# A change to a kernel

A Trainium2 kernel in raw Bass. Each change is traced through the code before it is run; then its result is given, and at the end why.

## The inputs

From the reference program:

~~~python
D_MODEL = 2048
BATCH = 1
SEQ = 512
DEPTH = 1
GRID_W = 64
CTX_LEN = 256
MLA_HEADS = 8
MLA_NOPE = 128
MLA_ROPE = 64
MLA_QK_DIM = MLA_NOPE + MLA_ROPE
MLA_V = 128
MLA_Q_RANK = 512
MLA_KV_RANK = 256
NA_HEADS = 8
NA_HEAD_DIM = 128
NA_KH = 8
NA_KW = 16
MLA_OUT = MLA_HEADS * MLA_V
NA_WIDTH = NA_HEADS * NA_HEAD_DIM
MIX_WIDTH = MLA_OUT + NA_WIDTH
IN_MLA = MLA_Q_RANK + MLA_KV_RANK + MLA_ROPE
IN_WIDTH = IN_MLA + 3 * NA_WIDTH
N_EXPERTS = 16
EC_CAPACITY_FACTOR = 2
D_EXPERT = 1024
ROPE_THETA = 10000.0
EPS = 1e-6
Q_BLOCK = 128
N_MOD = 6
MLA_SCALE = MLA_QK_DIM ** -0.5
NA_SCALE = NA_HEAD_DIM ** -0.5
kernel_name = "hybrid_mla_natten_ec_moe_dit"
_drawn_inputs = setup_inputs
def setup_inputs(seed: int = 0) -> dict:
    key = jax.random.key(seed)
    ks = jax.random.split(key, 32)
    f32 = jnp.float32
    D = D_MODEL
    def nrm(k, shape, scale):
        return jax.random.normal(k, shape, f32) * scale
    def gain(k, shape):
        return 1.0 + 0.02 * jax.random.normal(k, shape, f32)
    return {
        "x": nrm(ks[0], (BATCH, SEQ, D), 1.0),
        "c": nrm(ks[1], (BATCH, D), 1.0),
        "ctx": nrm(ks[2], (BATCH, CTX_LEN, D), 1.0),
        "c_ctx": nrm(ks[3], (D,), 1.0),
        "w_mod": nrm(ks[4], (DEPTH, D, N_MOD * D), 0.5 * D ** -0.5),
        "b_mod": nrm(ks[5], (DEPTH, N_MOD * D), 0.01),
        "g_norm1": gain(ks[6], (DEPTH, D)),
        "w_in": nrm(ks[7], (DEPTH, D, IN_WIDTH), D ** -0.5),
        "g_qa": gain(ks[8], (DEPTH, MLA_Q_RANK)),
        "w_qb": nrm(ks[9], (DEPTH, MLA_Q_RANK, MLA_HEADS * MLA_QK_DIM), MLA_Q_RANK ** -0.5),
        "g_kva": gain(ks[10], (DEPTH, MLA_KV_RANK)),
        "w_kvb": nrm(ks[11], (DEPTH, MLA_KV_RANK, MLA_HEADS * (MLA_NOPE + MLA_V)), MLA_KV_RANK ** -0.5),
        "g_q_mla": gain(ks[12], (DEPTH, MLA_QK_DIM)),
        "g_k_mla": gain(ks[13], (DEPTH, MLA_QK_DIM)),
        "g_q_na": gain(ks[14], (DEPTH, NA_HEAD_DIM)),
        "g_k_na": gain(ks[15], (DEPTH, NA_HEAD_DIM)),
        "rpb_na": nrm(ks[16], (DEPTH, NA_HEADS, 2 * NA_KH - 1, 2 * NA_KW - 1), 0.1),
        "g_out_mla": gain(ks[17], (DEPTH, MLA_OUT)),
        "g_out_na": gain(ks[18], (DEPTH, NA_WIDTH)),
        "w_out": nrm(ks[19], (DEPTH, MIX_WIDTH, D), MIX_WIDTH ** -0.5),
        "g_norm2": gain(ks[20], (DEPTH, D)),
        "w_router": nrm(ks[21], (DEPTH, D, N_EXPERTS), D ** -0.5),
        "w_gate": nrm(ks[22], (DEPTH, N_EXPERTS, D, D_EXPERT), D ** -0.5),
        "w_up": nrm(ks[23], (DEPTH, N_EXPERTS, D, D_EXPERT), D ** -0.5),
        "w_down": nrm(ks[24], (DEPTH, N_EXPERTS, D_EXPERT, D), D_EXPERT ** -0.5),
    }
def setup_inputs(seed=0):
    import zlib
    import numpy as np
    out = dict(_drawn_inputs(seed))
    spreads = {}
    factors = {'b_mod': 3.359,
     'g_norm1': 8.0,
     'g_qa': 8.0,
     'g_kva': 8.0,
     'g_q_mla': 8.0,
     'g_k_mla': 8.0,
     'g_q_na': 8.0,
     'g_k_na': 8.0,
     'rpb_na': 8.0,
     'g_out_mla': 8.0,
     'g_out_na': 8.0,
     'g_norm2': 8.0}
    for name, (base, spread) in spreads.items():
        noise = np.random.default_rng([zlib.crc32(name.encode()), seed]).standard_normal(out[name].shape)
        drawn = base * np.exp(spread * noise) if base else spread * noise
        out[name] = __import__('jax').numpy.asarray(drawn.astype(out[name].dtype))
    for name, factor in factors.items():
        out[name] = (out[name] * factor).astype(out[name].dtype)
    return out
~~~

## The kernel

This version passes the check below. Parts that the changes do not touch are left out, as marked.

~~~python
from contextlib import ExitStack
import numpy as np
import concourse.bass as bass
from concourse import mybir
F32 = mybir.dt.float32
F32R = mybir.dt.float32r
U32 = mybir.dt.uint32
ALU = mybir.AluOpType
ACT = mybir.ActivationFunctionType
AX = mybir.AxisListType
P = 128
D = 2048
# ... lines 13 to 16 left out
LT = SEQ // P
# ... lines 18 to 20 left out
HEADS = 8
# ... lines 22 to 38 left out
NB = 512
MODB = D // NB
# ... lines 41 to 65 left out
UNITS = 2 * LT
# ... lines 67 to 150 left out
def attention_plan():
    plan = []
    for h in range(HEADS):
        g = h + 1
        proj_a, proj_b, turns_at = (FIRST_A, FIRST_B, FIRST_TURNS) if h == 0 else (PROJ_A, PROJ_B, TURNS)
        for u in range(UNITS):
# ... lines 157 to 167 left out
            plan += [("prep_turn", g, i) for i in turns if len(turns) == 1]
            if g < HEADS and u in proj_b:
                plan.append(("proj", g, proj_b[u]))
            if g == HEADS:
                plan.append(("early", u // EARLY, u % EARLY))
            if n >= 1:
                plan.append(("turn", (n - 1) // UNITS, (n - 1) % UNITS))
            plan.append(("exp", h, u))
            if g < HEADS and u < 2:
                plan.append((("wkv_hi", "wkv_lo")[u], g, 0))
            plan += [("prep_turn", g, i) for i in turns[1:]]
            if n >= 2:
                plan.append(("out_turn", (n - 2) // UNITS, (n - 2) % UNITS))
            if g in NA_PASSES and u in NA_SPLIT:
                plan.append(("na_split", g, NA_SPLIT[u]))
            at = n - UNITS * 6 - SPLITS
            if 0 <= at <= SPLITS:
                plan += [("split_lo", 0, at - 1)] * (at > 0) + [("split_hi", 0, at)] * (at < SPLITS)
    h, last = HEADS - 1, UNITS - 1
    rest = [("early", n // EARLY, n % EARLY) for n in range(UNITS, 2 * EARLY)]
    plan += [("mix_low", h, last - 2), ("pv", h, last - 1)] + rest[0:2]
    plan += [("turn", h, last), ("out_turn", h, last - 1)] + rest[2:4]
    plan += [("pv", h, last), ("mix_low", h, last - 1)] + rest[4:]
    return plan + [("out_turn", h, last), ("mix_low", h, last)] + [(kind, 1, c) for c in range(SPLITS // 2) for kind in ("split_hi", "split_lo")]
PLAN = attention_plan()
def first_prep(s):
    at = s - BLOCK_AT[5]
    if at < 0:
        return []
    steps = []
    if at in (2, 3):
        steps.append((("ckv_hi", "ckv_lo")[at - 2], 0, 0))
    if at in (4, 5):
        steps.append((("wkv_hi", "wkv_lo")[at - 4], 0, 0))
    if at % 2 == 0 and at // 2 < PREP:
        steps.append(("proj", 0, at // 2))
    i = (at - 3) // 2
    if at >= 3 and at % 2 == 1 and i < PREP:
        steps += [("norm", 0, i)] * (i >= LT) + [("prep_turn", 0, i)]
    return steps
def out_depth(b):
    return KD // 2 if b < MODB else KD // 4
def out_unit(b, i):
    return 2 * b + i // 4 if b < MODB else b + MODB
def out_row(b, i):
    return i if b < MODB else HEADS + (b // MODB - 1) * (HEADS // 2) + i
LAST_TILES = [(2, 0), (2, 1), (3, 0), (2, 2), (3, 1), (2, 3), (3, 2), (3, 3)]
FINAL = [(nb, tile) for nb in range(MODB - 2) for tile in range(LT)] + LAST_TILES
ENDS = [(b, tile) for b in range(2 * MODB) for tile in range(LT)] + [(2 * MODB + nb, tile) for nb, tile in FINAL]
N_OUT = len(ENDS)
def end_of(b, tile):
    return ENDS.index((b, tile))
def final_of(nb, tile):
    return FINAL.index((nb, tile))
def out_steps():
    steps = [(0, 0, EARLY, 8), (0, 1, EARLY, 8), (0, 2, 0, 4), (0, 3, 0, 4), (0, 2, 4, 8), (0, 3, 4, 8)]
    steps += [(b, tile, 4 * c, 4 * c + 4) for b in range(1, MODB) for c in range(2) for tile in range(LT)]
    return steps + [(b, tile, 0, 4) for b in range(MODB, 3 * MODB - 2) for tile in range(LT)]
def out_plan():
    plan, due = [], []
    for at, (b, tile, lo, hi) in enumerate(out_steps()):
        plan.append(("project", b, tile, lo, hi))
        u = out_unit(b, lo)
        if b and tile < 2:
            plan.append(("split", u + 1, tile, 0, 0))
        elif u == 2 * OUT_BLOCKS - 3:
            plan.append(("split", u + 2, tile - 2, 0, 0))
        if b >= 2 * MODB:
            due += [(at + 1, "x1_turn", b - 2 * MODB, tile, 0, 0), (at + 2, "route", b - 2 * MODB, tile, 0, 0)]
        plan += [d[1:] for d in due if d[0] == at]
# ... lines 238 to 247 stand in the diff
            plan += after.get(2 * i + half, [])
    return plan
OUT_PLAN = out_plan()
class Arena:
    def __init__(self, tensor):
        self.tensor = tensor
    def take(self, at, *dims):
        at = int(at)
        n = int(np.prod(dims))
        flat = self.tensor[:, at:at + n]
        if len(dims) == 1:
            return flat
        names = "abc"[:len(dims)]
        sizes = dict(zip(names[1:], dims[1:]))
        return flat.rearrange(f"p ({' '.join(names)}) -> p {' '.join(names)}", **sizes)
def build_layer(nc, t, out):
    ctx = ExitStack()
    with ctx:
        def sb(name, shape, dt=F32):
            return ctx.enter_context(nc.sbuf_tensor(name, shape, dt))
        def ps(name, shape):
            return ctx.enter_context(nc.psum_tensor(name, shape, F32))
        def sem(name):
            return ctx.enter_context(nc.semaphore(name))
        def dram(name, shape):
            return nc.dram_tensor(name, shape, F32, kind="Internal").ap()
        modrow_d = dram("modrow_d", (1, D))
        qT_d = dram("qT_d", (HEADS, NA_D, SEQ))
        kT_d = dram("kT_d", (HEADS, NA_D, TOK))
        v_d = dram("v_d", (TOK, NA_W))
        x1_d = [dram(f"x1_d{i}", (SEQ, HALF)) for i in range(2)]
        K = 256
        arena = Arena(sb("arena", [P, ARENA_KB * K]))
        arena_at = nc.sbuf_base - 4 * ARENA_KB * K
        def own(name, at, *dims, dt=F32R):
            return nc.alloc_sbuf_tensor_at(name, [P, *dims], dt, offset=arena_at + 4 * int(at))[:]
        xT = own("xT", 0, KD, TOK, dt=F32)
        h_lo = own("h_lo", 0, KD, TOK)
        h_hi = own("h_hi", 48 * K, KD, TOK)
        mod_a = [arena.take((96 + 8 * i) * K, KQ, NB) for i in range(MOD_RING)]
        sq = [own(f"sq{i}", (168.5 + 3 * i) * K, TOK, dt=F32) for i in range(2)]
        sqsum, rowsum = own("sqsum", 174.5 * K, TOK, dt=F32), arena.take(177.5 * K, TOK)
        diag = [arena.take(180.5 * K + i * P, P) for i in range(2)]
        moda_sum = arena.take(184.5 * K, NB)
        rstd_b = own("rstd_b", 190.5 * K, TOK, dt=F32)
        mod_b = [arena.take(a * K, KQ, NB) for a in (96, 104, 199.5)]
        modacc = [arena.take((112 + 2 * i) * K, NB) for i in range(2)] + [arena.take((193.5 + 2 * i) * K, NB) for i in range(3)]
        junk_b = arena.take(116 * K, NB)
        cqT = arena.take(120 * K, Q_RANK // P, SEQ)
        ckvT = arena.take(128 * K, KV_RANK // P, TOK)
        ckv_lo = own("ckv_lo", 128 * K, KV_RANK // P, TOK)
        ckv_hi = own("ckv_hi", 199.5 * K, KV_RANK // P, TOK)
        kpe_rot = arena.take(134 * K, AT, ROPE)
        norm_q = [arena.take((135.5 + 2 * i) * K, Q_RANK) for i in range(2)]
        norm_kv = [arena.take((139.5 + i) * K, KV_RANK) for i in range(2)]
        na_nrm = [arena.take((135.5 + 2 * i) * K, 4, NA_D) for i in range(2)]
        w_raw = [own(f"wr{i}", (144.5 + 8 * i) * K, KQ * NB, dt=F32) for i in range(3)]
        w_lo = [own(f"wl{i}", (144.5 + 8 * i) * K, KQ * NB) for i in range(3)]
        w_hi = [own(f"wh{i}", (168.5 + 8 * i) * K, KQ * NB) for i in range(2)]
        stage = [arena.take((184.5 + 2 * i) * K, NB) for i in range(3)]
        mix_0 = own("mix_0", 0, 2, HEADS, SEQ)
        mix_1 = own("mix_1", 32 * K, 2, 2, HEADS // 2, SEQ)
        mix_hi, mix_lo = ([mix_0[:, i, k, :] for k in range(HEADS)] + [mix_1[:, k // (HEADS // 2), i, k % (HEADS // 2), :] for k in range(HEADS)]
                          for i in range(2))
        wo_raw = [own(f"wor{i}", (64 + 16 * i) * K, KD // 4, NB, dt=F32) for i in range(3)]
        wo_lo = [own(f"wol{i}", (64 + 16 * i) * K, KD // 4, NB) for i in range(3)]
        wo_hi = [own(f"woh{i}", (72 + 16 * i) * K, KD // 4, NB) for i in range(3)]
        m_at = (96 * K, 144.5 * K)
        m_qT = [arena.take(a, SEQ) for a in m_at]
        q_hi = [own(f"q_hi{i}", a, SEQ) for i, a in enumerate(m_at)]
# ... lines 318 to 435 left out
        MJ = ps("MJ", [P, 512])
        TR = ps("TR", [P, 512])
# ... lines 438 to 486 left out
        y_full, y_free, x1_add = sem("y_full"), sem("y_free"), sem("x1_add")
        route_set, few_full, few_set = sem("route_set"), sem("few_full"), sem("few_set")
        xt_full, xt_free, lg_part, lg_take, lg_full = (sem(n) for n in ("xt_full", "xt_free", "lg_part", "lg_take", "lg_full"))
# ... lines 490 to 538 left out
        def x1_block(nb, tile):
            return x1_d[nb // 2][tile * P:(tile + 1) * P, nb % 2 * NB:nb % 2 * NB + NB]
# ... lines 541 to 557 left out
        def _(sp):
# ... lines 559 to 610 left out
            def load_w_out(u):
                nb, group, c = (u // 2, 0, u % 2) if u < 2 * MODB else (u % MODB, 1, u // MODB - 2)
# ... lines 613 to 615 left out
                sp.dma_start(wo_raw[u % 3], t["w_out"][nb, group][:, part].rearrange("p (k n) -> p k n", n=NB)).then_inc(wr_in[u % 3], 16)
# ... lines 617 to 665 left out
            def store_x1(nb, u):
                cols = slice(nb * NB, (nb + 1) * NB)
                sp.wait_ge(x1_add, end_of(2 * MODB + nb, LT - 1) + 1)
                sp.wait_ge(wr_in[u % 3], wo_count(u))
                for tile in range(LT):
                    sp.dma_start(x1_block(nb, tile), x1[:, tile, cols]).then_inc(x1_out, 16)
# ... lines 672 to 683 left out
            sp.wait_ge(y_full, end_of(3 * MODB - 3, LT - 1) + 1)
            moe_load(1)
            store_x1(1, 2 * OUT_BLOCKS - 1)
            sp.wait_ge(y_full, end_of(3 * MODB - 2, LT - 1) + 1)
# ... lines 688 to 692 left out
            sp.wait_ge(x1_add, N_OUT)
# ... lines 694 to 711 left out
        def _(pe):
# ... lines 713 to 730 left out
            def three_passes(dst, k, tile, w, j, n, first, last):
# ... lines 732 to 735 left out
                return pe.matmul(dst, h_lo[:, k, rows], w_hi[w % 2][:, cols], start=False, stop=last)
# ... lines 737 to 947 left out
            def project(p, tile, steps):
                n, depth = end_of(p, tile), out_depth(p)
# ... lines 950 to 975 left out
                    project(0, h, (i,))
                elif kind == "proj":
                    project_prep(h, i)
                elif kind == "prep_turn":
                    turn_prep(h, i)
                elif kind == "scores":
                    scores(h, i)
                elif kind == "turn":
                    turn_probs(h, i)
                elif kind == "pv":
                    attend(h, i)
                elif kind == "out_turn":
                    turn_out(h, i)
            def turn_x1(nb, tile):
                r = final_of(nb, tile)
                pe.wait_ge(x1_add, end_of(2 * MODB + nb, tile) + 1)
                if r:
                    pe.wait_ge(xt_free, r)
                else:
                    pe.wait_ge(y_free, 2)
                for i in range(4):
                    k = 4 * nb + i
                    mm = pe.transpose(TR[:, i * P:(i + 1) * P], x1[:, tile, k * P:(k + 1) * P], ident[:])
                mm.then_inc(xt_full, 1)
            def route(nb, tile):
                r = final_of(nb, tile)
                pe.wait_ge(xt_free, r + 1)
                if r == 0:
                    pe.wait_ge(few_set, 2)
                for i in range(4):
                    k = 4 * nb + i
                    mm = pe.matmul(MJ[32 * i:32 * i + N_EXP, tile * P:(tile + 1) * P], w_route[:, k, :], x1T[r % 2][:, i, :],
                                   start=(r == 0), stop=(nb == MODB - 1), skip_group_check=True)
                mm.then_inc(lg_part, 1)
            def join_logits(tile):
                pe.wait_ge(lg_take, tile + 1)
                pe.wait_ge(y_free, N_OUT - 8)
                if tile >= 2:
                    pe.wait_ge(lg_step, 3 * (tile - 2) + 1)
                    pe.wait_ge(at_free, tile - 1)
                pe.matmul(LOGITS[tile % 2], lgT[:, tile % 2, :], sel[:], start=True, stop=True).then_inc(lg_full, 1)
            def keep_clock(n):
                for i in range(n):
                    pe.matmul(TM[:, NB:NB + P], ident[:], ones[:], start=True, stop=True)
            def shift_part():
                pe.wait_ge(router_in, 32)
                pe.wait_ge(route_set, 2)
                pe.wait_ge(y_free, 1)
                for k in range(KD):
                    mm = pe.matmul(MJ[0:1, 128:128 + N_EXP], shift2[:, k:k + 1], w_router[:, k, :], start=(k == 0), stop=(k == KD - 1))
                mm.then_inc(few_full, 1)
            def spread_shift():
                pe.wait_ge(few_set, 1)
                pe.matmul(MJ[:, 160:160 + N_EXP], ones[0:1, :], lbrow[:], start=True, stop=True).then_inc(few_full, 1)
            def turn_aff(tile):
                pe.wait_ge(lg_aff, tile + 1)
                pe.wait_ge(y_free, N_OUT - 8)
                if tile >= 2:
                    pe.wait_ge(at_free, tile - 1)
                pe.transpose(AFF[tile % 2][0:N_EXP, 0:P], probs_r[:, tile, 0:N_EXP], ident[:]).then_inc(at_full, 1)
            for kind, a, tile, lo, hi in OUT_PLAN:
                if kind == "project":
                    project(a, tile, range(lo, hi))
                    if (a, tile, lo) == (1, 0, 0):
                        shift_part()
                    if (a, tile, lo) == (1, 1, 0):
                        spread_shift()
                elif kind == "soft":
                    join_logits(tile)
                elif kind == "aff":
                    turn_aff(tile)
# ... lines 1047 to 1053 stand in the diff
                        keep_clock(2)
                    route(a, tile)
            def spread_lead(tile):
                pe.wait_ge(few_set, LEAD_FROM + tile + 1)
                if tile == 0:
                    pe.wait_ge(y_free, N_OUT)
                for e in range(2):
                    mm = pe.transpose(LEAD[e][:, tile * P:(tile + 1) * P], lead_p[:, tile, e:e + 1].broadcast_to([P, P]), ident[:])
                mm.then_inc(few_full, 1)
            def turn_picked():
                pe.wait_ge(few_set, REST_FROM + 1)
                for tile in range(LT):
                    mm = pe.transpose(SN[:, tile * N_EXP:(tile + 1) * N_EXP], picked[:, tile * P:(tile + 1) * P], ident[0:N_EXP, 0:N_EXP])
                mm.then_inc(few_full, 1)
            def count_picked():
                pe.wait_ge(few_set, REST_FROM + 2)
                flat = picked_t[:].rearrange("p a b -> p (a b)")
                for i in range(LT):
                    mm = pe.matmul(TN[:, i * N_EXP:LT * N_EXP], ones[:] if i else tri[:], flat[:, 0:(LT - i) * N_EXP],
                                   start=(i == 0), stop=(i == LT - 1))
                mm.then_inc(few_full, 1)
            join_logits(LT - 1)
            spread_lead(0)
            spread_lead(1)
            turn_aff(LT - 2)
            spread_lead(2)
            keep_clock(4)
            spread_lead(3)
            turn_aff(LT - 1)
            keep_clock(28)
            def gather_first(k):
                if k == 0:
                    pe.wait_ge(member_set, 1)
                if k in (0, 4):
                    pe.wait_ge(x1_scaled, LT * (k // 4 + 1))
                if k >= 2:
                    pe.wait_ge(xt2_free, k - 1)
                if k >= KD // 2:
                    if k == KD // 2:
                        pe.wait_ge(rows_set, 1)
                    at = (k - KD // 2) * P
                    pe.transpose((TR, MJ)[k % 2][:, 0:P], rows_0[:, at:at + P], ident[:]).then_inc(xt2_full, 1)
                    return
                for tile in range(LT):
                    mm = pe.matmul((TR, MJ)[k % 2][:, 0:P], x1[:, tile, k * P:(k + 1) * P], member[:, tile, :],
                                   start=(tile == 0), stop=(tile == LT - 1))
                mm.then_inc(xt2_full, 1)
            def gather(pair, q):
                if q == 0:
                    if pair == 2:
                        pe.wait_ge(x1_scaled, LT * MODB)
                    pe.wait_ge(member_set, pair + 2)
                    pe.wait_ge(pay_set, 2 * pair)
                if q == 1:
                    pe.wait_ge(mt_set, pair)
                pe.wait_ge(xt2_free, 16 * pair + max(4 * (q - 1), 0))
                dst = (TR, MJ)[q % 2]
                if pair == 1:
                    if q == 0:
                        pe.wait_ge(rows_set, 2)
                    for i in range(4):
                        k = 4 * q + i
                        mm = pe.transpose(dst[:, i * P:(i + 1) * P], rows_1[:, k * P:(k + 1) * P], ident[:])
                    mm.then_inc(xt2_full, 1)
                    return
                for i in range(4):
                    k = 4 * q + i
                    for tile in range(LT):
                        mm = pe.matmul(dst[:, i * P:(i + 1) * P], x1[:, tile, k * P:(k + 1) * P], member[:, tile, :],
                                       start=(tile == 0), stop=(tile == LT - 1))
# ... lines 1124 to 1255 left out
        def _(sc):
# ... lines 1257 to 1286 left out
            def squares(n):
# ... lines 1288 to 1299 left out
                else:
                    for i in range(4):
                        last = sc.activation(junk_b[:, i * P:(i + 1) * P], bank(n)[:, i * P:(i + 1) * P], ACT.Square,
                                             accum_out=n_ss[:, 4 * (n % 2) + i:4 * (n % 2) + i + 1])
                    last.then_inc(ss_done, 1)
# ... lines 1305 to 1312 left out
            def turned(n):
                sc.wait_ge(tq_full, n + 1)
                if n < LT:
                    for i in range(4):
                        last = sc.activation(cqT[:, i, n * P:(n + 1) * P], TR[:, i * P:(i + 1) * P], ACT.Copy, scale=gqa[:, i:i + 1])
                    last.then_inc(tq_free, 1)
                elif n < Q_ACC:
                    tile = n - LT
                    for i in range(2):
                        last = sc.activation(ckvT[:, i, tile * P:(tile + 1) * P], TR[:, i * P:(i + 1) * P], ACT.Copy, scale=gkva[:, i:i + 1])
                    last.then_inc(tq_free, 1)
# ... lines 1324 to 1363 left out
            for s in range(S_FROM, S_TO):
# ... lines 1365 to 1369 left out
                if n is not None and n < V_ACC:
                    squares(n)
# ... lines 1372 to 1383 left out
                    elif kind == "ckv_hi":
                        high_latents()
                    elif kind == "wkv_hi":
                        high_wkv(g)
            def softmax_exp(h, u):
                n, tile = UNITS * h + u, u // 2
                sc.wait_ge(mx_done, n + 1)
                if n >= 2:
                    sc.wait_ge(t_full, n - 1)
                if u % 2 == 0:
                    c = 4 * (h % 2) + tile
                    sc.wait_ge(m_rsd, PREP * h + tile + 1)
                    sc.activation(probs_m.rearrange("p (a b) -> p a b", b=KEYS_2), SM_KEYS, ACT.Exp, bias=nmx[:, 0:1], scale=q_rs[:, c:c + 1],
                                  accum_out=lsum[:, n % 4:n % 4 + 1]).then_inc(exp_done, 1)
                else:
                    sc.activation(probs_n, biased, ACT.Exp, bias=nmx[:, 1:2], accum_out=lsum[:, n % 4:n % 4 + 1]).then_inc(exp_done, 1)
            def take_turned(h, u):
                n = UNITS * h + u
                sc.wait_ge(t_full, n + 1)
                if n >= 2:
                    sc.wait_ge(pv_full, n - 1)
                else:
                    wait_spilled(sc, N_ACC - Q_ACC)
                if u % 2 == 0:
                    sc.copy(probsT_m[:, 4:6, :], TM[:, 512:768].rearrange("p (a b) -> p a b", b=P)).then_inc(pt_a, 1)
                else:
                    sc.copy(probsT_n, TN[:].rearrange("p (a b) -> p a b", b=P)).then_inc(pt_a, 1)
            def take_out(h, u):
                n, tile, group = UNITS * h + u, u // 2, u % 2
                one = rinv[:, n % 4:n % 4 + 1]
                sc.wait_ge(pv_full, n + 1)
                sc.wait_ge(rinv_done, n + 1)
                if n >= 2:
                    sc.wait_ge(ot_full, n - 1)
                sc.activation(o_sb[:, n % 2, :], O[group], ACT.Copy, scale=one).then_inc(o_set, 1)
                sc.wait_ge(o_set, n + 1)
                if n:
                    sc.wait_ge(o_free, n)
                sc.activation(junk_c, o_sb[:, n % 2, :], ACT.Square,
                              accum_out=o_ss[:, LT * group + tile, h:h + 1]).then_inc(o_free, 1)
            def high_out(h, u):
                n, tile = UNITS * h + u, u // 2
                k = (u % 2) * HEADS + h
                sc.wait_ge(ot_full, n + 1)
                sc.activation(mix_hi[k][:, tile * P:(tile + 1) * P], OT[u % 2], ACT.Copy, scale=gout[:, k:k + 1]).then_inc(mix_high, 1)
            def high_w_out(u, c):
                two = slice(2 * c, 2 * c + 2)
                if c == 0:
                    sc.wait_ge(wr_in[u % 3], wo_count(u))
                    if u >= 3:
                        wait_unit(sc, u - 3)
                sc.activation(wo_hi[u % 3][:, two, :], wo_raw[u % 3][:, two, :], ACT.Copy).then_inc(wo_high, 1)
            for kind, h, i in PLAN:
                if kind == "proj":
                    square_prep(h, i)
                elif kind == "wkv_hi":
                    high_wkv(h)
                elif kind == "exp":
                    softmax_exp(h, i)
                elif kind == "turn":
                    take_turned(h, i)
                elif kind == "pv":
                    take_out(h, i)
                elif kind == "out_turn":
                    high_out(h, i)
                elif kind == "split_hi":
                    high_w_out(2 * h + i // 2, i % 2)
            def router_exp(tile):
                one = slice(tile % 2, tile % 2 + 1)
                sc.wait_ge(lg_step, 3 * tile + 3)
# ... lines 1454 to 1466 stand in the diff
                              accum_out=e_ss[:, tile, nb:nb + 1]).then_inc(e_sqd, 1)
            for kind, a, tile, lo, hi in OUT_PLAN:
                if kind == "split":
# ... lines 1470 to 1476 stand in the diff
                    sc.dma_start(x1_block(MODB - 1, tile), x1[:, tile, D - NB:D]).then_inc(rows_out, 16)
            router_exp(LT - 1)
            sc.wait_ge(x1_out, 16 * LT * (MODB - 1))
            sc.wait_ge(e_rsd, 2 * LT)
            for nb in range(MODB):
                if nb == MODB - 1:
                    sc.wait_ge(rows_out, 16 + 16 * LT)
                cols = slice(nb * NB, (nb + 1) * NB)
                for tile in range(LT):
                    sc.activation(x1[:, tile, cols], x1[:, tile, cols], ACT.Copy, scale=e_rs[:, tile:tile + 1]).then_inc(x1_scaled, 1)
            sc.wait_ge(rows_0_in, 16)
            sc.activation(rows_0, rows_0, ACT.Copy, scale=rows_rs[0]).then_inc(rows_set, 1)
            def high_rows(pair, b):
                sc.wait_ge(y_done, 4 * pair + b + 1)
                sc.copy(y_hi[b % 2], y_sb[b % 2]).then_inc(y_high, 1)
            for pair in range(PAIRS):
                if pair:
                    high_rows(pair - 1, 3)
                if pair == 0:
                    sc.wait_ge(rows_1_in, 32)
                    sc.activation(rows_1, rows_1, ACT.Copy, scale=rows_rs[1]).then_inc(rows_set, 1)
                if pair == PAIRS - 1:
                    for j in range(MODB):
                        sc.wait_ge(sum_gated, 2 * LT * (j + 1))
                        sc.copy(gate2_b[:, j * NB:(j + 1) * NB], (SN, TN)[j % 2][:]).then_inc(gate2_set, 1)
                sc.wait_ge(mt_full, pair + 1)
                sc.copy(memberT, MJ[:]).then_inc(mt_set, 1)
                sc.wait_ge(blocks_done, 2 * pair + 1)
                if pair:
                    sc.wait_ge(at2_full, 2 * pair)
                for b in range(2):
                    sc.activation(act_on[pair][:, b * NB:(b + 1) * NB], SM[:, b * NB:(b + 1) * NB], ACT.Silu).then_inc(silu_done, 1)
                for b in range(3):
                    high_rows(pair, b)
        @block.gpsimd
        def _(po):
            po.memset(ones[:], 1.0).then_inc(filled, 1)
            po.memset(halves[:], -0.5).then_inc(filled, 1)
            po.memset(csil[:], 0.0).then_inc(filled, 1)
            po.memset(brow[:], 0.0).then_inc(filled, 1)
            po.wait_ge(filled, 2)
            def root(ms, out_ap, done, n=1):
                po.tensor_tensor(out_ap, ms, halves[:, 0:n], ALU.pow).then_inc(done, 1)
            po.wait_ge(ss_step, 4)
            root(x_ms, x_rstd, ss_step, AT)
            def rotate(dst, rows, tile, scratch, done, n0, twice=False):
                half = ROPE // 2
                po.tensor_tensor(scratch[:, 0, :], rows, cos2[:, tile, :], ALU.mult).then_inc(done, 1)
                po.tensor_tensor(scratch[:, 1, 0:half], rows[:, half:ROPE], sin2[:, tile, 0:half], ALU.mult).then_inc(done, 1)
                po.tensor_tensor(scratch[:, 1, half:ROPE], rows[:, 0:half], sin2[:, tile, half:ROPE], ALU.mult).then_inc(done, 1)
                po.wait_ge(done, n0 + 3)
                turned, crossed = scratch[:, 0, :], scratch[:, 1, :]
                if twice:
                    turned, crossed = (a.unsqueeze(1).broadcast_to([P, 2, ROPE]) for a in (turned, crossed))
                return po.tensor_tensor(dst, turned, crossed, ALU.add)
            def roots(n):
                po.wait_ge(ss_done, n + 1)
                if n >= 2:
                    po.wait_ge(acc_free, n - 1)
                one = slice(n % 2, n % 2 + 1)
                if n < LT:
                    po.tensor_scalar(qa_ms[:, one], qa_ss[:, one], 1.0 / Q_RANK, EPS, ALU.mult, ALU.add).then_inc(ms_done, 1)
                    po.wait_ge(ms_done, n + 1)
                    root(qa_ms[:, one], qa_rstd[:, one], rs_done)
                elif n < Q_ACC:
                    c, tile = 2 * (n % 2), n - LT
                    po.tensor_scalar(kpe_eps[:, tile:tile + 1], b_ss[:, c + 1:c + 2], 1.0 / QK, EPS, ALU.mult, ALU.add)
                    po.tensor_scalar(b_ms[:, one], b_ss[:, c:c + 1], 1.0 / KV_RANK, EPS, ALU.mult, ALU.add).then_inc(ms_done, 1)
                    po.wait_ge(ms_done, n + 1)
                    root(b_ms[:, one], b_rstd[:, one], rs_done)
# ... lines 1547 to 1640 left out
        def _(ve):
# ... lines 1642 to 1899 left out
                elif kind == "split_lo":
                    low_w_out(2 * h + i // 2, i % 2)
            ve.wait_ge(o_free, UNITS * HEADS)
            ve.tensor_reduce(g_ss, o_ss, AX.X, ALU.add).then_inc(g_rsd, 1)
            ve.wait_ge(m_rope, LT * HEADS)
            ve.scalar_tensor_tensor(mul2[:], modcol2[:, KD:2 * KD], 1.0, g2[:], ALU.add, ALU.mult).then_inc(route_set, 1)
            ve.wait_ge(route_set, 1)
            ve.wait_ge(router_in, 32)
            ve.tensor_tensor(w_route, w_router, mul2[:].unsqueeze(2).broadcast_to([P, KD, N_EXP]), ALU.mult).then_inc(route_set, 1)
            ve.wait_ge(res_in, 32)
            ve.wait_ge(g_rsd, 3)
            def residual(p, tile):
                n, group, nb = end_of(p, tile), min(p // MODB, 1), p % MODB
                cols = slice(nb * NB, (nb + 1) * NB)
                ve.wait_ge(y_full, n + 1)
                if n >= 2:
                    ve.wait_ge(x1_add, n - 1)
                ve.scalar_tensor_tensor(gated[n % 2], y_bank(n), g_rs[:, LT * group + tile:LT * group + tile + 1], gate1_b[:, cols],
                                        ALU.mult, ALU.mult).then_inc(y_free, 1)
                ve.wait_ge(y_free, n + 1)
                ve.tensor_tensor(x1[:, tile, cols], x1[:, tile, cols], gated[n % 2], ALU.add).then_inc(x1_add, 1)
            def take_logits(tile):
                ve.wait_ge(lg_part, final_of(MODB - 1, tile) + 1)
                if tile >= 2:
                    ve.wait_ge(lg_full, tile - 1)
                ve.tensor_copy(lgT[:, tile % 2, :], MJ[:, tile * P:(tile + 1) * P]).then_inc(lg_take, 1)
            def soft(tile):
                a = tile % 2
                one = slice(a, a + 1)
                ve.wait_ge(e_rsd, 2 * tile + 1)
                ve.wait_ge(lg_full, tile + 1)
                ve.scalar_tensor_tensor(logits[:, tile, :], LOGITS[a], e_rs[:, tile:tile + 1], lbias[:],
                                        ALU.mult, ALU.add).then_inc(lg_step, 1)
                ve.wait_ge(lg_step, 3 * tile + 1)
                ve.tensor_reduce(r_mx[:, one], logits[:, tile, :], AX.X, ALU.max).then_inc(lg_step, 1)
                ve.wait_ge(lg_step, 3 * tile + 2)
                ve.tensor_scalar(r_nmx[:, one], r_mx[:, one], -1.0, None, ALU.mult).then_inc(lg_step, 1)
            def soft_end(tile):
                a = tile % 2
                one, p = slice(a, a + 1), probs_r[:, tile, 0:N_EXP]
                ve.wait_ge(lg_exp, tile + 1)
                ve.reciprocal(r_inv[:, one], r_sum[:, one]).then_inc(lg_rec, 1)
                ve.wait_ge(lg_rec, tile + 1)
                ve.tensor_scalar(lead_p[:, tile, :], probs_r[:, tile, 0:2], r_inv[:, one], 2.0 ** 60, ALU.mult, ALU.mult).then_inc(few_set, 1)
                ve.wait_ge(few_set, LEAD_FROM + tile + 1)
                ve.tensor_scalar(p, p, r_inv[:, one], None, ALU.mult).then_inc(lg_aff, 1)
            def take_aff(tile):
                n = P // ROWS
                ve.wait_ge(at_full, tile + 1)
                dst = affT[0:N_EXP, :].rearrange("e (r c) -> e c r", c=GRID_W)[:, n * tile:n * tile + n, :]
                ve.tensor_copy(dst, AFF[tile % 2][0:N_EXP, 0:P].rearrange("e (c r) -> e c r", r=ROWS)).then_inc(at_free, 1)
            def last_squares():
                last = x1[:, LT - 1, D - NB:D]
                ve.wait_ge(x1_add, N_OUT)
                ve.wait_ge(e_sqd, LT * MODB - 1)
                ve.tensor_tensor_reduce(junk_d, last, last, 1.0, 0.0, ALU.mult, ALU.add,
                                        e_ss[:, LT - 1, MODB - 1:MODB]).then_inc(e_sqd, 1)
            def square_sum(tile):
                ve.wait_ge(e_sqd, final_of(MODB - 1, tile) + 1)
                ve.tensor_reduce(e_sum[:, tile:tile + 1], e_ss[:, tile, :], AX.X, ALU.add).then_inc(e_sumd, 1)
            for kind, a, tile, lo, hi in OUT_PLAN:
                if kind == "split":
                    low_w_out(a, tile)
                elif kind == "project":
                    if hi == out_depth(a):
                        residual(a, tile)
                    if (a, tile, lo) == (1, 0, 0):
                        ve.wait_ge(few_full, 1)
                        ve.tensor_copy(lbrow[:], MJ[0:1, 128:128 + N_EXP]).then_inc(few_set, 1)
                    if (a, tile, lo) == (1, 1, 0):
# ... lines 1970 to 1976 stand in the diff
                    soft(tile)
                elif kind == "soft_end":
                    soft_end(tile)
                elif kind == "aff":
# ... lines 1981 to 1990 stand in the diff
            ve.wait_ge(router_in, 48)
            for e in range(2):
                for tile in range(LT):
                    n = LT * e + tile
                    if n == 0:
                        ve.wait_ge(few_full, LEAD_FROM + LT)
                    if n >= 2:
                        ve.wait_ge(few_set, LEAD_FROM + LT + n - 1)
                    ve.scalar_tensor_tensor(junk_lead[n % 2], LEAD[e], lead_p[:, tile, e:e + 1], lead_mask[:, tile, :], ALU.subtract, ALU.is_gt,
                                            accum_out=lead_rank[:, tile, e:e + 1]).then_inc(few_set, 1)
                    if (e, tile) == (0, 0):
                        take_aff(LT - 1)
            ve.wait_ge(few_set, RANKED)
            ve.tensor_scalar(lead_slot, lead_rank, 1.0, None, ALU.add).then_inc(few_set, 1)
            ve.wait_ge(few_set, REST_FROM)
            scores_e = affT[0:N_EXP, :]
            def top_eight(r):
                eight = slice(8 * r, 8 * r + 8)
                if r == 0:
                    ve.wait_ge(at_free, LT)
                else:
                    ve.wait_ge(top_step, 2 * r)
                ve.max(topv[:, eight], scores_e).then_inc(top_step, 1)
                ve.wait_ge(top_step, 2 * r + 1)
                ve.match_replace(scores_e, topv[:, eight], scores_e, -1.0).then_inc(top_step, 1)
            def pick():
                ve.wait_ge(top_step, 2 * CAP // 8)
                ve.tensor_scalar(picked.rearrange("e (c r) -> e c r", r=ROWS), scores_e.rearrange("e (r c) -> e c r", c=GRID_W), -1.0, None,
                                 ALU.is_equal).then_inc(few_set, 1)
            def take_picked():
                ve.wait_ge(few_full, ALL_FROM + 1)
                ve.tensor_copy(picked_t[:], SN[:, 0:LT * N_EXP].rearrange("p (a b) -> p a b", b=N_EXP)).then_inc(few_set, 1)
            def take_slots():
                ve.wait_ge(few_full, ALL_FROM + 2)
                ve.wait_ge(few_set, REST_FROM + 2)
                ve.tensor_tensor(slot_t[:], TN[:, 0:LT * N_EXP].rearrange("p (a b) -> p a b", b=N_EXP), picked_t[:],
                                 ALU.mult).then_inc(few_set, 1)
                ve.wait_ge(few_set, REST_FROM + 3)
            def members(pair):
                if pair:
                    ve.wait_ge(ix_full, pair)
                    ve.wait_ge(mt_full, pair)
                ve.tensor_tensor(member.rearrange("p t (e s) -> p t e s", s=CAP),
                                 slot_no.unsqueeze(1).unsqueeze(1).broadcast_to([P, LT, 2, CAP]),
                                 (slot_t[:, :, 2 * pair:2 * pair + 2] if pair else lead_slot).unsqueeze(3).broadcast_to([P, LT, 2, CAP]),
                                 ALU.is_equal).then_inc(member_set, 1)
            def add_scales():
                ve.wait_ge(e_rsd, 2 * LT)
                ve.tensor_copy(token_no[:, :, 1], e_rs).then_inc(idx_set, 1)
            def members_ahead():
                ve.tensor_tensor(member_1.rearrange("p t (e s) -> p t e s", s=CAP),
                                 slot_no.unsqueeze(1).unsqueeze(1).broadcast_to([P, LT, 2, CAP]),
                                 slot_t[:, :, 2:4].unsqueeze(3).broadcast_to([P, LT, 2, CAP]),
                                 ALU.is_equal).then_inc(member_set, 1)
            def take_index(pair):
                ve.wait_ge(idx_full, pair + 1)
                ve.tensor_copy(rows_rs[pair], SN[:, 1:2])
                ve.tensor_copy(rows_idx[pair], SN[:, 0:1]).then_inc(idx_set, 1)
            def take_first(k):
                ve.wait_ge(xt2_full, k + 1)
                ve.tensor_scalar(xsT[:, k, :], (TR, MJ)[k % 2][:, 0:P], mul2[:, k:k + 1], shift2[:, k:k + 1],
                                 ALU.mult, ALU.add).then_inc(xt2_free, 1)
            def take_xsT(pair, q):
                ve.wait_ge(xt2_full, KD + 4 * (pair - 1) + q + 1)
                src = (TR, MJ)[q % 2]
                for i in range(4):
                    k = 4 * q + i
                    ve.tensor_scalar(xsT[:, k, :], src[:, i * P:(i + 1) * P], mul2[:, k:k + 1], shift2[:, k:k + 1],
                                     ALU.mult, ALU.add).then_inc(xt2_free, 1)
            def take_rows(pair):
# ... lines 2061 to 2270 left out
~~~

## The check

Each version is built for the chip and then run in the instruction-level simulator with its race detector on. The run must end, and the outputs must be finite and agree with the reference within bounds. A version can fail by a data race, a semaphore race, a deadlock, NaN or inf, wrong values, a read of memory that it has not written, or a refusal by the build. The simulator fills memory that was never written with NaN and refuses most reads of bytes that still belong to an earlier tile.

## Change 1, to the kernel above

~~~diff
--- before.py
+++ after.py
@@ -238,10 +238,11 @@
     after = {1: [d[1:] for d in due if d[0] == at + 1], 3: [d[1:] for d in due if d[0] > at + 1] + [("x1_turn", 2, 0, 0, 0)],
              5: [("route", 2, 0, 0, 0), ("x1_turn", 2, 1, 0, 0)], 7: [("route", 2, 1, 0, 0), ("x1_turn", 3, 0, 0, 0)],
              9: [("route", 3, 0, 0, 0), ("x1_turn", 2, 2, 0, 0)], 10: [("soft", 0, 0, 0, 0)],
-             11: [("route", 2, 2, 0, 0), ("x1_turn", 3, 1, 0, 0)], 12: [("soft_end", 0, 0, 0, 0)],
-             13: [("route", 3, 1, 0, 0), ("x1_turn", 2, 3, 0, 0)], 14: [("soft", 0, 1, 0, 0), ("aff", 0, 0, 0, 0)],
-             15: [("route", 2, 3, 0, 0), ("x1_turn", 3, 2, 0, 0), ("squares", 0, 0, 0, 0), ("soft_end", 0, 1, 0, 0), ("route", 3, 2, 0, 0),
-                  ("x1_turn", 3, 3, 0, 0), ("soft", 0, 2, 0, 0), ("aff", 0, 1, 0, 0), ("route", 3, 3, 0, 0), ("soft_end", 0, 2, 0, 0)]}
+             11: [("route", 2, 2, 0, 0), ("x1_turn", 3, 1, 0, 0), ("exp", 0, 0, 0, 0)], 12: [("soft_end", 0, 0, 0, 0)],
+             13: [("route", 3, 1, 0, 0), ("x1_turn", 2, 3, 0, 0)],
+             14: [("route", 2, 3, 0, 0), ("x1_turn", 3, 2, 0, 0), ("soft", 0, 1, 0, 0), ("aff", 0, 0, 0, 0), ("exp", 0, 1, 0, 0)],
+             15: [("squares", 0, 0, 0, 0), ("route", 3, 2, 0, 0), ("x1_turn", 3, 3, 0, 0), ("soft_end", 0, 1, 0, 0), ("soft", 0, 2, 0, 0),
+                  ("route", 3, 3, 0, 0), ("aff", 0, 1, 0, 0), ("exp", 0, 2, 0, 0), ("soft_end", 0, 2, 0, 0)]}
     for i, (nb, tile) in enumerate(LAST_TILES):
         for half in range(2):
             plan.append(("project", 2 * MODB + nb, tile, 2 * half, 2 * half + 2))
@@ -1047,7 +1048,7 @@
                 elif kind == "x1_turn":
                     if (a, tile) == (MODB - 1, LT - 1):
                         pe.wait_ge(y_free, N_OUT - 1)
-                        keep_clock(2)
+                        keep_clock(6)
                     turn_x1(a, tile)
                 elif kind == "route":
                     if (a, tile) == (MODB - 1, LT - 1):
@@ -1454,13 +1455,18 @@
                 sc.activation(probs_r[:, tile, 0:N_EXP], logits[:, tile, :], ACT.Exp, bias=r_nmx[:, one],
                               accum_out=r_sum[:, one]).then_inc(lg_exp, 1)
             def take_x1(nb, tile):
-                r = final_of(nb, tile)
+                r, last = final_of(nb, tile), nb == MODB - 1
+                if last and tile < LT - 1:
+                    sc.wait_ge(x1_add, end_of(2 * MODB + nb, tile) + 1)
+                    square_x1(nb, tile)
                 sc.wait_ge(xt_full, r + 1)
                 if r >= 2:
                     sc.wait_ge(lg_part, r - 1)
                 sc.copy(x1T[r % 2], TR[:].rearrange("p (a b) -> p a b", b=P)).then_inc(xt_free, 1)
-                if (nb, tile) == (MODB - 1, LT - 1):
-                    return
+                if not last:
+                    square_x1(nb, tile)
+            def square_x1(nb, tile):
+                r = final_of(nb, tile)
                 if r:
                     sc.wait_ge(e_sqd, r)
                 sc.activation(junk_d, x1[:, tile, nb * NB:(nb + 1) * NB], ACT.Square,
@@ -1470,7 +1476,7 @@
                     high_w_out(a, tile)
                 elif kind == "x1_turn":
                     take_x1(a, tile)
-                elif kind == "soft_end":
+                elif kind == "exp":
                     router_exp(tile)
                 if (kind, a) == ("route", MODB - 1):
                     sc.wait_ge(x1_add, end_of(3 * MODB - 1, tile) + 1)
@@ -1970,7 +1976,9 @@
                         ve.wait_ge(few_full, 2)
                         ve.tensor_copy(lbias[:], MJ[:, 160:160 + N_EXP]).then_inc(few_set, 1)
                 elif kind == "squares":
+                    square_sum(LT - 2)
                     last_squares()
+                    square_sum(LT - 1)
                 elif kind == "soft":
                     if tile == 0:
                         ve.wait_ge(few_set, 2)
@@ -1981,10 +1989,8 @@
                     take_aff(tile)
                 elif kind == "route" and a == MODB - 1:
                     take_logits(tile)
-                    if tile < LT - 1:
+                    if tile < LT - 2:
                         square_sum(tile)
-                    if tile == LT - 2:
-                        square_sum(LT - 1)
             soft(LT - 1)
             take_aff(LT - 2)
             soft_end(LT - 1)
~~~

### Trace

1. The hunks in order.
- `out_plan`, `after` table: new kind `exp`. At 14, `route (2,3)`, `x1_turn (3,2)` now come before `soft 1`. At 15, `squares` comes first and `route (3,3)` precedes `aff 1`. Touches MJ, TR, LOGITS, AFF.
- PE: `keep_clock(2)` becomes `keep_clock(6)`, writing TM[:, 512:640].
- Scalar `take_x1`/`square_x1`: for nb = 3, tiles 0 to 2, the square precedes the TR copy and waits on `x1_add`. Touches `junk_d`, `e_ss`, `e_sqd`.
- Scalar: `router_exp` moves from `soft_end` to `exp`. Touches `probs_r`, `r_sum`, `lg_exp`.
- Vector `squares`: adds `square_sum(2)` before and `square_sum(3)` after `last_squares`.
- Vector `route`: `square_sum` only for tiles 0 and 1.

2. Order of the turned blocks. `FINAL` gives r = 8 (2,0), 9 (2,1), 10 (3,0), 11 (2,2), 12 (3,1), 13 (2,3), 14 (3,2), 15 (3,3). The new `x1_turn` order is 3:(2,0), 5:(2,1), 7:(3,0), 9:(2,2), 11:(3,1), 13:(2,3), 14:(3,2), 15:(3,3), which is rising r. The routes follow: 5, 7, 9, 11, 13, 14, then two at 15, also rising. `pe.wait_ge(xt_free, r)` before a turn and `xt_free, r + 1` before a route keep TR and `x1T[r % 2]` ordered. At 14, (3,2) is turned before the last half of project (3,3), but its `x1_add` wait is met by `residual` at 13.

3. Does `e_sqd` stay in order? N_OUT = 32 + 16 = 48. Scalar squares run r = 0 to 14 with `sc.wait_ge(e_sqd, r)`. The (3,3) trip does neither square, since `tile < LT - 1` is false and `not last` is false. For (3,2), `x1_add` must reach 47; vector's residual at 13 gives it, with no need of PE's turn. Vector then runs `square_sum(2)`, waiting for 15; `last_squares`, waiting for `x1_add` 48 and `e_sqd` 15; and `square_sum(3)`, waiting for 16, which `last_squares` supplies. `e_sumd` increments still come for tiles 0, 1, 2, 3. The shared `junk_d` is ordered by the `e_sqd` wait. Closed. The GpSimd consumer of `e_sumd` is left out.

4. Softmax scratch. `exp 0` waits `lg_step` 3, given by `soft 0` at 10. `soft_end 0` at 12 waits `lg_exp` 1. `soft 1` uses slot 1. `soft 2` overwrites `r_nmx[0]`, last read by exp 0, after `soft_end(0)` waited `lg_exp` 1. `exp 2` overwrites `r_sum[0]`; its wait `lg_step` 9 follows vector's own `lg_rec` wait of tile 0. For tile 3, `soft_end(1)` waited `lg_exp` 2 before `soft(3)` writes slot 1. Closed by those waits.

5. Can the new order block? At 14 PE does route (2,3), turn (3,2), join 1 (`lg_take` 2, set by vector at 13), then `turn_aff(0)` (`lg_aff` 1, set at 12). Scalar does take (2,3) at 13, take (3,2), then exp 1, waiting `lg_step` 6 from vector's `soft(1)`, which needs `lg_full` 2 from join 1. At 15, vector squares, takes logits 2 (`lg_part` 15 from route (3,2), which needs `xt_free` 15), does soft_end 1 (`lg_exp` 2), soft 2 (`lg_full` 3; join 2 needs `lg_take` 3, `lg_step` 1, `at_free` 1), takes logits 3 (`lg_part` 16, `lg_full` 2), take_aff 1, soft_end 2 (`lg_exp` 3). Scalar's `route (3,3)` waits `x1_add` 48, given at the residual. Every wait points backwards in the plan, so no cycle appears.

6. MJ is a single PSUM bank ([P, 512] fp32 = 2 KiB). PE writes it in `route`: `MJ[32 * i:32 * i + N_EXP, tile * P:(tile + 1) * P]`, in all four quadrants. Vector reads it in `take_logits`: `ve.tensor_copy(lgT[:, tile % 2, :], MJ[:, tile * P:(tile + 1) * P])`, all 128 partitions. The Trainium skill's PSUM page says a TensorE write and a VectorE read in one bank and quadrant collide even at disjoint columns, and must be guarded by bank rather than by address. So each `take_logits(t)` must be ordered with the next `route`.

7. Testing that guard in the old order. Take 0 at 9; join 0 at 10 waits `lg_take` 1; route (2,2) at 11. Take 1 at 13; join 1 at 14 waits `lg_take` 2; route (2,3) at 15. Take 2 follows route (3,2); join 2 waits `lg_take` 3 before route (3,3). The join between each pair closed the bank hazard every time.

8. The same in the new order. Tile 0 is unchanged. Tile 2: PE has route (3,2), turn (3,3), join 2 with `lg_take` 3, route (3,3); still closed. Tile 1: route (3,1) at 13 raises `lg_part` to 13, which lets vector's `take_logits(1)` read MJ columns 128 to 255. PE then does turn (2,3), project (3,3) first half, route (2,3) writing MJ columns 384 to 511, turn (3,2), and only then join 1 with `pe.wait_ge(lg_take, tile + 1)`. The guard now stands after the write.

9. Does another wait order `take_logits(1)` before route (2,3)? Turn (2,3) waits `x1_add` 46 and `xt_free` 13; vector gave both conditions' data before reaching take 1. Route (2,3) waits `xt_free` 14. Scalar's copy for r = 13 waits `xt_full` 14 and `lg_part` 12; its earlier exp 0 waits `lg_step` 3, set at 10. None comes from vector after take 1. Project (3,3) has left-out waits; a `y_free` wait could reach at most 47 before its own output is taken, and residual (3,2) gives 47 before `take_logits(1)` on vector. Any such value is thus no evidence that the MJ read is done. `square_sum(1)` leads to `e_sumd` and `e_rsd`, which PE does not wait on in any printed line here. On the printed lines the pair is unordered.

10. How likely in time? The PE turn and half projection lie between, so the vector copy may usually finish first. That is a schedule margin, not an ordering; the bytes differ (columns 128 to 255 against 384 to 511), so values would stay right and only the bank rule is broken.

11. The clock matmuls. `keep_clock(6)` repeats writes that `keep_clock(2)` already made, after `y_free` 47; no new bank. Whether AFF or LOGITS lies in TM's bank is in left-out lines. Both old and new have soft 1 and aff 0 before it, so its relation to their reads is the same; nothing is concluded from it.

12. New scalar accesses. `square_x1(3, tile)` reads x1 columns 1536 to 2047 after `x1_add` n + 1, so the residual write is complete; PE's transpose and the DMA only read too. `square_sum(3)` reads `e_ss[:, 3, 3]` after `e_sqd` 16. Both close.

13. Weighing: counts, values and progress hold. The one fault is the bank MJ, read by `take_logits(1)` and written by the moved route (2,3) with no semaphore between, since the `lg_take` 2 wait moved behind it. The forecast is a race reported as a PSUM bank conflict; the remaining doubt is whether the detector orders by semaphores for disjoint columns, and the left-out waits of `project`.

Verdict before the run: it fails with a data race (chance of passing: 30 in 100).

### Result

The version failed with a data race.

~~~text
PsumBankConflict: PSUM bank conflict (core 0): PE WRITE(MJ) and the earlier DVE READ(MJ) both use PSUM bank 6, partitions 0-31, and nothing orders them: the earlier instruction is DVE instruction #1335 and engine PE is only synchronized with DVE instructions through #1329.
Prior Instruction I-16065 : DVE TensorCopy wait:S[lg_part]>=13 out=[dt.float32@arena_set+37504:[[53248, 128], [1, 128]]] in=[dt.float32@MJ_set+128:[[512, 128], [1, 128]]]  update:S[lg_take]++1
Current Instruction I-6764 :  PE Matmult wait:S[xt_free]>=14 out=[dt.float32@MJ_set+384:[[512, 16], [1, 128]]] in=[dt.float32@arena_set+36352:[[53248, 128], [1, 128]], dt.float32@cst_set+584:[[1234, 128], [1, 16]]] start_tensor_calc=False stop_tensor_calc=False tile_size=(128, 32) tile_position=(0, 0) 
~~~

## Trying a fix

Steps 8 and 9 found it: DVE #1335 is `take_logits(1)` (`lg_part` 13, MJ+128), the PE write is `route(2, 3)` (`xt_free` 14, MJ+384), with PE synchronized only through #1329. `route` itself must wait for every earlier take, so the guard follows any plan order.

~~~diff
--- before.py
+++ after.py
@@ -1002,4 +1002,7 @@
                 r = final_of(nb, tile)
                 pe.wait_ge(xt_free, r + 1)
+                taken = sum(final_of(MODB - 1, i) < r for i in range(LT))
+                if taken:
+                    pe.wait_ge(lg_take, taken)
                 if r == 0:
                     pe.wait_ge(few_set, 2)
~~~

Routes r = 11 and 12 wait for `lg_take` 1, r = 13 and 14 for 2, r = 15 for 3. Each take follows its own earlier route on vector, and takes 2 and 3 need only `lg_full` 1 and 2, already issued by joins, so no cycle appears. What remains is a second conflict hidden so far, likely around TM, LOGITS or AFF, whose banks are left out. Chance of passing: 88 in 100.

The patched version passed the check.

The run confirms the forecast: no further conflict showed around TM, LOGITS or AFF, whose left-out banks were a guess; no chip ran the patched version. The patch cures the fault; only r = 13 gains order, giving up overlap with `take_logits(1)`. "`route` itself must wait" is too strong: `join_logits(1)` before that route would serve. "Any plan order" is too wide: `taken` is counted from `FINAL`, so it fits only plans that keep the routes in rising r. "need only `lg_full` 1 and 2" is false: takes 2 and 3 also wait for `lg_part` 15 and 16.

## Why change 1 failed

The deciding rule is in the Trainium skill's PSUM page: two engines in one bank and quadrant must be ordered, even at disjoint columns. Before the change, `join_logits(1)` stood ahead of route (2,3) and its wait protected the read. The page reports error 1004 and mostly wrong data for colliding reads; whether these two would overlap in time on a chip was not tested.

The trace in hindsight. The forecast of the first run was right. Step 8 decided it, and step 9 found no other order on the printed lines.

Step 10 is false where it says "so values would stay right". The Trainium skill's PSUM page says colliding readers mostly get wrong data, disjoint columns included. Its timing margin was a guess.

Step 9 has a slip: "vector gave both conditions' data". `xt_free` 13 is incremented by Scalar's `sc.copy`; `x1_add` 46 alone is Vector's. The conclusion stands.

The failing run settles the doubt about disjoint columns and shows that the left-out waits of `project` do not order the pair. Step 11 left the banks of AFF and LOGITS open because those lines are not printed; the patched version passed with the six clock matmuls in place.

To carry over. When a plan table moves a PSUM access ahead of a step that carried a semaphore wait, check whether that wait ordered another engine's read or write in the same PSUM bank and quadrant, even at other columns.
